# A change to a kernel

A Trainium2 kernel in raw Bass. Each change is traced through the code before it is run; then its result is given, and at the end why.

## The inputs

From the reference program:

~~~python
D_MODEL = 1024
BATCH = 1
SEQ = 256
DEPTH = 2
N_MIXERS = 3
N_HEADS = 8
HEAD_DIM = D_MODEL // N_HEADS
ROT_DIM = HEAD_DIM // 4
ROPE_THETA = 500000.0
MOBA_BLOCK = 256
MOBA_TOPK = 3
Q_CHUNK = 16
POOL_WINDOWS = (2, 4, 8, 16)
N_POOL_GROUPS = len(POOL_WINDOWS)
POOL_GROUP_DIM = D_MODEL // N_POOL_GROUPS
CONV_WIDTH = 3
D_FF = 4 * D_MODEL
NORM_EPS = 1e-6
NEG_INF = -1e30
CHUNK = 64
N_A_LAYERS = DEPTH // 2
N_B_LAYERS = DEPTH - N_A_LAYERS
MLA_HEADS = 8
Q_LORA = 384
KV_LORA = 256
NOPE_DIM = 128
ROPE_DIM = 64
V_DIM = 128
ROPE_THETA_2 = 10000.0
Q_BLOCK = 128
B_HEADS = 16
B_HEAD_DIM = 64
LEFT_CHUNKS = 8
BAND = (LEFT_CHUNKS + 1) * CHUNK
MAX_REL = 256
REL_TABLE = MAX_REL + CHUNK
D_FF_2 = -(-8 * D_MODEL // (3 * 256)) * 256
EPS = 1e-6
_drawn_inputs = setup_inputs
def setup_inputs(seed=0):
    out = dict(first_inputs(seed))
    for name, value in second_inputs(seed + 1).items():
        if name != "x":
            out[name + "_2"] = value
    return out
def setup_inputs(seed=0):
    import zlib
    import numpy as np
    out = dict(_drawn_inputs(seed))
    spreads = {}
    factors = {'norm_mix': 4.478, 'mla_g_q_2': 4.225, 'b_rel_table_2': 3.767}
    for name, (base, spread) in spreads.items():
        noise = np.random.default_rng([zlib.crc32(name.encode()), seed]).standard_normal(out[name].shape)
        drawn = base * np.exp(spread * noise) if base else spread * noise
        out[name] = __import__('jax').numpy.asarray(drawn.astype(out[name].dtype))
    for name, factor in factors.items():
        out[name] = (out[name] * factor).astype(out[name].dtype)
    return out
~~~

## The kernel

This version passes the check below. Parts that the changes do not touch are left out, as marked.

~~~python
from contextlib import ExitStack
import concourse.bass as bass
from concourse import mybir
F32 = mybir.dt.float32
F32R = mybir.dt.float32r
I32 = mybir.dt.int32
ALU = mybir.AluOpType
ACT = mybir.ActivationFunctionType
P = 128
T = 256
TT = T // P
D = 1024
KT = D // P
DFF1 = 4 * D
DFF2 = 2816
W = 2048
SLOTS = 4
HALF = 512
FC = 256
EPS = 1e-6
# ... lines 21 to 29 left out
H1, HD1, ROT1 = 8, 128, 16
QL, KVL, ROT2 = 384, 256, 32
REL = 320
C_IDENT = 0
# ... lines 34 to 36 left out
C_BAND = C_CHUNKED + T
C_ONES = C_BAND + 4 * 3 * P
NCONST = C_ONES + P
CHUNKS = []
def plan():
    def add(kind, n, width=W):
        first = len(CHUNKS)
# ... lines 44 to 46 left out
        first = len(CHUNKS)
# ... lines 48 to 54 left out
        first = len(CHUNKS)
# ... lines 56 to 61 left out
    at = {}
# ... lines 63 to 79 left out
AT = plan()
# ... lines 81 to 103 left out
NORMS = ["mix0", "mlp0", "mix1", "mlp1", "final", "pre0", "lora", "post0", "fpre0", "fpost0",
         "kvsrc", "post1", "fpre1", "fpost1"]
NORM = {name: i for i, name in enumerate(NORMS)}
def two_blocks(nc, a, out):
    with ExitStack() as ctx:
        def sb(name, shape, dt=F32):
            return ctx.enter_context(nc.sbuf_tensor(name, shape, dt))
        def sem(name):
            return ctx.enter_context(nc.semaphore(name))
# ... lines 113 to 116 left out
        xs = sb("xs", [P, TT, D])
        junk = sb("junk", [P, D])
        act_hi = sb("act_hi", [P, KT, T], F32R)
        act_lo = sb("act_lo", [P, KT, T], F32R)
        rows = sb("rows", [P, ROW_SLOTS, D])
        const = sb("const", [P, NCONST])
        arena = sb("arena", [P, 8192])
# ... lines 124 to 129 left out
        NA = ROT1 + ROT2
        ang = sb("ang", [P, TT, NA])
        turns = sb("turns", [P, TT, NA])
        red = sb("red", [P, TT, NA])
        red2 = sb("red2", [P, TT, NA])
        cos = sb("cos", [P, TT, NA])
# ... lines 136 to 148 stand in the diff
        relu = arena[:, 0:512]
        hf = arena[:, 512:1024]
        gate = arena[:, 1024:1536]
        bias = arena[:, 0:2048].rearrange("p (a n) -> p a n", a=8)
        probs = sb("probs", [P, 3, 3 * P])
        probsT = sb("probsT", [P, 2, 3 * P])
        V = xs
        V2 = arena[:, 2048:4096].rearrange("p (t n) -> p t n", t=TT)
        ident = const[:, C_IDENT:C_IDENT + P]
# ... lines 158 to 160 left out
        ps = ctx.enter_context(nc.psum_tensor("ps", [P, 8 * HALF], F32))
        def bank(b, lo=0, hi=HALF):
            return ps[:, b * HALF + lo:b * HALF + hi]
# ... lines 164 to 166 left out
        w_used = sem("w_used")
        row_loaded = [sem(f"row_loaded{s}") for s in range(ROW_SLOTS)]
        first_row_loaded = sem("first_row_loaded")
        row_used = sem("row_used")
# ... lines 171 to 182 left out
        x_ready = sem("x_ready")
        squares = sem("squares")
        var_ready = sem("var_ready")
        root_ready = sem("root_ready")
        xs_ready = sem("xs_ready")
        turned = sem("turned")
        act_hi_ready = sem("act_hi_ready")
        act_lo_ready = sem("act_lo_ready")
        acc_part = sem("acc_part")
        pool_part = sem("pool_part")
        scale_ready = sem("scale_ready")
# ... lines 194 to 196 left out
        qkv_v = sem("qkv_copied_dve")
        roped = sem("roped")
        heads_turned = sem("heads_turned")
# ... lines 200 to 211 stand in the diff
        kn_copied = sem("kn_copied")
        v_copied = sem("v_copied")
        kT_copied = sem("kT_copied")
        vs_copied = sem("vs_copied")
        qT_copied = sem("qT_copied")
        class Ffn:
            def __init__(self, name, first):
                self.first = first
                self.scaled = sem(name + "_scaled")
                self.act_done = sem(name + "_act_done")
                self.h_done = sem(name + "_h_done")
                self.hi_done = sem(name + "_hi_done")
                self.lo_done = sem(name + "_lo_done")
# ... lines 225 to 230 stand in the diff
                self.normed = sem(name + "_normed")
                self.p_turned = sem(name + "_p_turned")
                self.p_copied = sem(name + "_p_copied")
                self.mixed = sem(name + "_mixed")
                self.o_hi = sem(name + "_o_hi")
                self.o_lo = sem(name + "_o_lo")
        mlp = [Ffn("mlp0", AT["mlp0"]), Ffn("mlp1", AT["mlp1"])]
        ffn = [Ffn("ffn0", AT["ffn0"]), Ffn("ffn1", AT["ffn1"])]
# ... lines 239 to 244 stand in the diff
                "pre1": 7, "fpre1": 8}
        XSR = {"mix0": 0, "mlp0": 1, "mix1": 2, "mlp1": 3, "pre0": 4, "lora": 5, "fpre0": 6,
               "kvsrc": 7, "pre1": 8, "fpre1": 9}
        ACTN = {"mix0": 0, "mlp0": 1, "mix1": 2, "mlp1": 3, "pre0": 4, "lora": 5, "fpre0": 6,
                "kvsrc": 7, "pre1": 8, "fpre1": 9}
        ACC = {"wo": 0, "mlp0": 1, "mlp1": 2, "mwo": 3, "ffn0": 4, "bwo": 5, "ffn1": 6}
# ... lines 251 to 257 stand in the diff
            return h, t, slice(h * HALF, (h + 1) * HALF)
        def act_quarter(acts, name, p):
            h, t, _ = quarter(name, p)
            return acts[:, 4 * h:4 * h + 4, t * P:(t + 1) * P]
# ... lines 262 to 267 stand in the diff
        w_down1 = a["mlp_w_down"].rearrange("l (n k p) f -> l n p k f", p=P, k=2)
        w_gate2 = a["ffn_w_gate_2"].rearrange("l (k p) (n f) -> l n p k f", p=P, f=FC)
        w_up2 = a["ffn_w_up_2"].rearrange("l (k p) (n f) -> l n p k f", p=P, f=FC)
# ... lines 271 to 315 left out
        def row(name, lo=0, hi=D):
            return rows[:, ROW[name] % ROW_SLOTS, lo:hi]
        def wait_row(eng, name):
            if name == "mix0":
                eng.wait_ge(first_row_loaded, 16)
            else:
                eng.wait_ge(row_loaded[ROW[name] % ROW_SLOTS], ROW_LANDED[name])
# ... lines 323 to 397 left out
        BOTH = "both token tiles"
        def norm_stat(name, t, what, lo=0, hi=1):
            n = 2 * NORM[name]
            return stat[:, what, n:n + 2, 0] if t is BOTH else stat[:, what, n + t, lo:hi]
        def squares_after(name, t):
            n = 2 * NORM[name] + t + 1
            if NORM[name] > NORM["lora"]:
                n += 2
            elif name == "lora":
                n += t + 1
            return n
# ... lines 409 to 467 left out
        def _(act):
# ... lines 469 to 479 left out
            def hi_before(c):
                while cursor[0] < NCH and PREV[cursor[0]] < c:
                    hi_next()
# ... lines 483 to 486 left out
            def sum_squares(name, t, src, width, col=0):
                nc.scalar.activation(junk[:, col * HALF:col * HALF + width], src, ACT.Square,
                                     accum_out=norm_stat(name, t, 0, col, col + 1)).then_inc(squares, 1)
            def root(name, t, width=1):
                count = 2 if t is BOTH else 1
                act.wait_ge(var_ready, 2 * NORM[name] + (2 if t is BOTH else t + 1))
                nc.scalar.activation(norm_stat(name, t, 2, 0, width), norm_stat(name, t, 1, 0, width),
                                     ACT.Sqrt).then_inc(root_ready, count)
            def stats(name):
                for t in range(TT):
                    act.wait_ge(x_ready, x_done(name, t))
                    if t:
                        act.wait_ge(squares, squares_after(name, 0))
                    sum_squares(name, t, x[:, t, :], D)
                root(name, BOTH)
            def copy_turned(name):
                for p in range(4):
                    act.wait_ge(turned, 4 * TURN[name] + p + 1)
                    nc.scalar.activation(act_quarter(act_hi, name, p), bank(4 + p).rearrange("p (k t) -> p k t", t=P),
                                         ACT.Copy).then_inc(act_hi_ready, 1)
            def attention(at, w_o):
                pairs = at.heads == 16
                for h in range(at.heads + 3):
# ... lines 510 to 515 left out
                    if 0 <= g < at.heads and (not pairs or g % 2):
                        act.wait_ge(at.mixed, g + 1)
                        k = g // 2 if pairs else g
                        nc.scalar.activation(act_hi[:, k, :], bank(7, 0, T), ACT.Copy).then_inc(at.o_hi, 1)
                    if h < at.heads:
                        act.wait_ge(at.maxed, h + 1)
                        for t in range(TT):
# ... lines 523 to 529 stand in the diff
                        preload(ACT.Sqrt)
                    if due(cursor[0], w_o, h, at.heads):
                        hi_next()
            def mlp_layer(f, layer):
                n0 = f.first
                def head(i, first):
                    act.wait_ge(w_used, n0 + 1 if first else i * 2 + n0)
# ... lines 537 to 539 left out
                def tail(i, first, last=False):
                    act.wait_ge(f.h_done, i + 1)
                    if not first and not last:
                        act.wait_ge(w_used, i * 2 + (n0 + 1))
# ... lines 544 to 619 left out
            for b in range(4):
                act.wait_ge(pooled, b + 1)
                nc.scalar.activation(act_hi[:, 2 * b:2 * b + 2, :].rearrange("p k t -> p (k t)"), bank(4 + b),
                                     ACT.Copy).then_inc(act_hi_ready, 1)
            hi_before(AT["pool"])
            copy_turned("mlp1")
# ... lines 626 to 674 stand in the diff
            copy_turned("fpre0")
            stats("fpre0")
            preload(ACT.Silu)
            ffn_layer(ffn[0])
            hi_before(ffn[0].first + 32)
# ... lines 680 to 683 left out
            act.wait_ge(diagonal_ready, 2 * SPREAD["kvsrc"] + 2)
            for n in range(2):
                c = AT["kvv"] + 2 * n
                hi_before(c + 1)
                act.wait_ge(w_used, c + 2)
                nc.scalar.activation(V2[:, 0, n * HALF:(n + 1) * HALF], bank(2 * n), ACT.Copy,
                                     scale=norm_stat("kvsrc", 0, 6)).then_inc(vs_copied, 1)
# ... lines 691 to 701 left out
        def _(dve):
            cursor = [0]
            links = [0]
            def link(ins):
                links[0] += 1
                ins.then_inc(chain, 1)
                dve.wait_ge(chain, links[0])
# ... lines 709 to 712 left out
            def lo_before(c):
                while cursor[0] < NCH and PREV[cursor[0]] < c:
                    lo_next()
# ... lines 716 to 719 left out
            def mean_square(name, t, widths=(D,), before=None):
                dve.wait_ge(squares, squares_after(name, 1 if t is BOTH else t))
                for i, w in enumerate(widths):
                    ins = nc.vector.tensor_scalar(norm_stat(name, t, 1, i, i + 1), norm_stat(name, t, 0, i, i + 1),
                                                  norm_stat(before, t, 4) if before else 1.0 / w, EPS,
                                                  ALU.mult, ALU.add)
                ins.then_inc(var_ready, 2 if t is BOTH else 1)
# ... lines 727 to 742 left out
            def scaled(dst, src, name, t, gain, col=0):
                return nc.vector.scalar_tensor_tensor(out=dst, in0=src, scalar=norm_stat(name, t, 6, col, col + 1),
                                                      in1=gain, op0=ALU.mult, op1=ALU.mult)
            def norm(name):
                inverse_root(name, BOTH)
                wait_row(dve, name)
                for p in range(4):
                    h, t, cols = quarter(name, p)
# ... lines 751 to 764 left out
            def late_roots(name, square=False):
                inverse_root(name, BOTH)
                if square:
                    link(nc.vector.tensor_tensor(norm_stat(name, BOTH, 4), norm_stat(name, BOTH, 6),
                                                 norm_stat(name, BOTH, 6), ALU.mult))
                else:
                    dve.sem_inc(scale_ready, 2)
            def gained(name, p):
# ... lines 773 to 784 stand in the diff
                for p in range(4):
                    dve.wait_ge(act_hi_ready, 4 * ACTN[name] + p + 1)
                    nc.vector.tensor_tensor(act_quarter(act_lo, name, p), bank(4 + p).rearrange("p (k t) -> p k t", t=P),
                                            act_quarter(act_hi, name, p).bitcast(F32), ALU.subtract)\
                        .then_inc(act_lo_ready, 1)
            def residual(done, acc, scales=None, then=None):
                for p in range(4):
                    h, t, cols = quarter(then, p)
                    dve.wait_ge(*((acc_part, 3 * acc + p + 1) if p < 3 else (w_used, done)))
                    part = bank(2 * t + h)
                    if scales:
                        ins = nc.vector.scalar_tensor_tensor(out=x[:, t, cols], in0=part,
                                                             scalar=norm_stat(scales, t, 4),
                                                             in1=x[:, t, cols], op0=ALU.mult, op1=ALU.add)
                    else:
                        ins = nc.vector.tensor_tensor(x[:, t, cols], x[:, t, cols], part, ALU.add)
                    ins.then_inc(x_ready, 1)
                    if then:
                        gained(then, p)
            def post(name, before=None, then=None):
                wait_row(dve, name)
                for t in range(TT):
# ... lines 807 to 809 left out
                    for h in range(2):
                        cols = slice(h * HALF, (h + 1) * HALF)
# ... lines 812 to 817 left out
            def rope(src, dst, c, s, n, tmp):
                x1, x2 = src
                y1, y2 = dst
                nc.vector.tensor_tensor(tmp[0], x1, c, ALU.mult)
                nc.vector.tensor_tensor(tmp[1], x2, s, ALU.mult)
                nc.vector.tensor_tensor(tmp[2], x2, c, ALU.mult)
                link(nc.vector.tensor_tensor(tmp[3], x1, s, ALU.mult))
                nc.vector.tensor_tensor(y1, tmp[0], tmp[1], ALU.subtract)
                return nc.vector.tensor_tensor(y2, tmp[2], tmp[3], ALU.add)
            def attention(at, masks, w_o):
                pairs = at.heads == 16
                for h in range(at.heads + 4):
                    if h < at.heads:
# ... lines 831 to 833 left out
                        for t in range(TT):
                            lo, hi = (0, P) if t == 0 else (P, 3 * P)
                            ins = nc.vector.tensor_tensor_reduce(
# ... lines 837 to 844 stand in the diff
                        c = at.col + 2 * g
                        link(nc.vector.reciprocal(soft[:, 3, c:c + 2], soft[:, 2, c:c + 2]))
                        for t in range(TT):
                            lo, hi = (0, P) if t == 0 else (P, 3 * P)
                            ins = nc.vector.tensor_scalar(probs[:, g % 3, lo:hi], probs[:, g % 3, lo:hi],
# ... lines 850 to 852 left out
                    if 0 <= g < at.heads and (not pairs or g % 2):
                        k = g // 2 if pairs else g
                        dve.wait_ge(at.o_hi, k + 1)
                        nc.vector.tensor_tensor(act_lo[:, k, :], bank(7, 0, T), act_hi[:, k, :].bitcast(F32),
                                                ALU.subtract).then_inc(at.o_lo, 1)
                    if h and due(cursor[0], w_o, h - 1, at.heads):
                        lo_next()
            def hidden_lo(f, i, last=False):
                hi, lo = (last_hhi, last_hlo) if last else (hhi, hlo)
                dve.wait_ge(f.hi_done, i + 1)
# ... lines 863 to 869 stand in the diff
                    if not first:
                        dve.wait_ge(f.lo_done, i)
                    nc.vector.tensor_tensor(hf, relu, relu, ALU.mult).then_inc(f.h_done, 1)
                lo_before(n0)
# ... lines 874 to 876 left out
                with dve.Fori(0, (NM - 2) // 2) as n:
                    for u in range(2):
                        i = n * 2 + 1 + u
                        square(i)
                        for m in (3 + 2 * u + extra, 4 + 2 * u + extra):
# ... lines 882 to 887 stand in the diff
            def ffn_layer(f, name):
                n0 = f.first
                def scale_gate(i, value, first=False):
                    dve.wait_ge(w_used, value)
                    if not first:
                        dve.wait_ge(f.act_done, i)
                    nc.vector.tensor_tensor(by_token(gate), by_token(bank(4)), scales_2, ALU.mult)\
                        .then_inc(f.scaled, 1)
                def gated(i, value, first=False):
                    dve.wait_ge(f.act_done, i + 1)
                    dve.wait_ge(w_used, value)
                    if not first:
                        dve.wait_ge(f.lo_done, i)
                    nc.vector.tensor_tensor(hf, relu, bank(5), ALU.mult).then_inc(f.h_done, 1)
# ... lines 902 to 954 left out
            for n in range(6):
# ... lines 956 to 960 left out
                if n < 4:
                    dve.wait_ge(qkv_v, n + 1)
                    dve.wait_ge(qkv_a, n + 1)
                    v4 = qk_tok[:, :, n * HALF:(n + 1) * HALF].rearrange("p t (h d) -> p t h d", d=HD1)
                    halves = (v4[:, :, :, 0:ROT1], v4[:, :, :, ROT1:2 * ROT1])
                    tmp = [rope_tmp[:, q, 0:TT * 4 * ROT1].rearrange("p (t h d) -> p t h d", t=TT, d=ROT1)
# ... lines 967 to 979 left out
            for b in range(4):
                dve.wait_ge(act_hi_ready, 4 * ACTN["mix1"] + b + 1)
                nc.vector.tensor_tensor(act_lo[:, 2 * b:2 * b + 2, :].rearrange("p k t -> p (k t)"), bank(4 + b),
                                        act_hi[:, 2 * b:2 * b + 2, :].rearrange("p k t -> p (k t)").bitcast(F32),
                                        ALU.subtract).then_inc(act_lo_ready, 1)
            lo_before(AT["pool"])
            wait_row(dve, "pool_scale")
            for p in range(4):
                h, t, cols = quarter("mlp1", p)
                dve.wait_ge(*((pool_part, p + 1) if p < 3 else (w_used, AT["pool"] + 1)))
                link(nc.vector.tensor_tensor(xs[:, t, cols], bank(2 * t + h), row("pool_scale")[:, cols], ALU.mult))
                nc.vector.tensor_tensor(x[:, t, cols], x[:, t, cols], xs[:, t, cols], ALU.add).then_inc(x_ready, 1)
                gained("mlp1", p)
# ... lines 993 to 1063 stand in the diff
            split_turned("fpre0")
            diagonals("fpre0")
            ffn_layer(ffn[0], "fpre0")
            lo_before(ffn[0].first + 32)
# ... lines 1068 to 1070 left out
            dve.wait_ge(turned, 4 * TURN["kvsrc"] + 4)
# ... lines 1072 to 1074 left out
            for j in range(4):
                lo_before(AT["kvk"] + j)
                dve.wait_ge(w_used, AT["kvk"] + j + 1)
# ... lines 1078 to 1102 left out
        def _(pe):
            def wait_chunk(value):
                pe.wait_ge(lo_ready, value)
            def product(dst, left, right, start, stop, **kw):
                nc.tensor.matmul(dst, lhsT=left[0], rhs=right[0], start=start, stop=False, **kw)
                nc.tensor.matmul(dst, lhsT=left[0], rhs=right[1], start=False, stop=False, **kw)
                return nc.tensor.matmul(dst, lhsT=left[1], rhs=right[0], start=False, stop=stop, **kw)
            def slot(c):
                s = SLOT[c]
                return (whi[:, s, :], wlo[:, s, :])
            def cols(w, lo, hi):
# ... lines 1114 to 1123 stand in the diff
                    for k in range(k0, k1):
                        ins = nc.tensor.transpose(bank(4 + p, (k - k0) * P, (k - k0 + 1) * P),
                                                  xs[:, t, k * P:(k + 1) * P], ident)
                    ins.then_inc(turned, 1)
            def wait_acts(name, count=4):
                pe.wait_ge(act_lo_ready, 4 * ACTN[name] + count)
# ... lines 1130 to 1325 left out
            for n, (h, t) in enumerate(QUARTERS):
# ... lines 1327 to 1333 left out
                ins.then_inc(pool_part if n < 3 else w_used, 1)
# ... lines 1335 to 1337 left out
            for t in range(TT):
                for j in range(4):
                    c = AT["wa"] + j
                    wait_chunk(c + 1)
                    if j % 2 == 0:
# ... lines 1343 to 1395 stand in the diff
                    for k in range(2):
                        vals = tuple(w[:, k * D:(k + 1) * D].rearrange("p (h d) -> p h d", d=256)[:, :, 128:256]
# ... lines 1398 to 1405 stand in the diff
                nc.tensor.matmul(o, lhsT=qT[:, h, t * P:(t + 1) * P], rhs=kT[:, h, keys(t)], start=True, stop=False)
                lo = 64 * (h % 2)
                return nc.tensor.matmul(o, lhsT=qrT[lo:lo + 64, h // 2, t * P:(t + 1) * P],
                                        rhs=krT[lo:lo + 64, keys(t)], start=False, stop=True)
# ... lines 1410 to 1413 left out
            for j in range(4):
# ... lines 1415 to 1418 left out
                tiles_out(slot(c), 4 + j % 2, "kvsrc" if j == 0 else None).then_inc(w_used, 1)
# ... lines 1420 to 1438 left out
                tiles_out(slot(c), 4 + j % 2, "pre1" if j == 0 else None).then_inc(w_used, 1)
# ... lines 1440 to 1466 left out
        at = C_BAND + g * 3 * P
# ... lines 1468 to 1490 left out
~~~

## The check

Each version is built for the chip and then run in the instruction-level simulator with its race detector on. The run must end, and the outputs must be finite and agree with the reference within bounds. A version can fail by a data race, a semaphore race, a deadlock, NaN or inf, wrong values, a read of memory that it has not written, or a refusal by the build. The simulator fills memory that was never written with NaN and refuses most reads of bytes that still belong to an earlier tile.

## Change 1, to the kernel above

~~~diff
--- before.py
+++ after.py
@@ -136,13 +136,14 @@
         sin = sb("sin", [P, TT, NA])
         stat = sb("stat", [P, 7, 2 * len(NORMS), 2])
         scale_row = sb("scale_row", [P, T])
+        q_scale = sb("q_scale", [P, 2, TT])
         table = sb("table", [P, 10])
         soft = sb("soft", [P, 4, 2 * (8 + 8 + 16)])
         qk_tok = arena[:, 0:4096].rearrange("p (t n) -> p t n", t=TT)
         qT = arena[:, 4096:6144].rearrange("p (h t) -> p h t", t=T)
         kT = arena[:, 6144:8192].rearrange("p (h t) -> p h t", t=T)
         rope_tmp = junk[:, 0:1024].rearrange("p (a n) -> p a n", a=4)
-        lora = arena[:, 0:1408].rearrange("p (t n) -> p t n", t=TT)
+        key_row = arena[:, 0:512].rearrange("p (a t) -> p a t", a=2)
         qr_tok = arena[:, 1408:2432].rearrange("p (t n) -> p t n", t=TT)
         qrT = arena[:, 2432:3456].rearrange("p (h t) -> p h t", t=T)
         krT = arena[:, 3456:3712]
@@ -200,12 +201,13 @@
         heads_copied = sem("heads_copied")
         pooled = sem("pooled")
         acc_wa = sem("acc_wa")
-        lora_a = sem("lora_copied_act")
-        lora_v = sem("lora_copied_dve")
+        key_diagonals = sem("key_diagonals")
+        key_rows_made = sem("key_rows_made")
+        key_rows_copied = sem("key_rows_copied")
+        kr_scaled = sem("kr_scaled")
         kr_copied = sem("kr_copied")
         kr_roped = sem("kr_roped")
         qn_copied = sem("qn_copied")
-        qr_copied = sem("qr_copied")
         qr_turned = sem("qr_turned")
         qr_roped = sem("qr_roped")
         qrT_copied = sem("qrT_copied")
@@ -225,6 +227,7 @@
         class Attn:
             def __init__(self, name, heads, scale, first_col):
                 self.heads, self.scale, self.col = heads, scale, first_col
+                self.by_row = None
                 self.scored = sem(name + "_scored")
                 self.maxed = sem(name + "_maxed")
                 self.exped = sem(name + "_exped")
@@ -239,6 +242,7 @@
         moba = Attn("moba", 8, 128.0 ** -0.5, 0)
         mla = Attn("mla", 8, 192.0 ** -0.5, 16)
         chk = Attn("chk", 16, 64.0 ** -0.5, 32)
+        mla.by_row = q_scale
         XR = {"mix0": 0, "mlp0": 1, "mix1": 2, "mlp1": 3, "final": 4, "pre0": 5, "fpre0": 6,
               "kvsrc": 7, "pre1": 7, "fpre1": 8}
         TURN = {"mix0": 0, "mlp0": 1, "mlp1": 2, "pre0": 3, "lora": 4, "fpre0": 5, "kvsrc": 6,
@@ -251,7 +255,8 @@
         BY_QUARTERS = ("mlp0", "mix1", "mlp1", "final", "pre0")
         def x_done(name, t):
             return 4 * XR[name] + (3 + t if name in BY_QUARTERS else 2 * (t + 1))
-        BY_TILES = ("fpre0", "kvsrc", "pre1", "fpre1")
+        BY_TILES = ("lora", "fpre0", "kvsrc", "pre1", "fpre1")
+        TAKEN_AT = {"pre0": "final"}
         SPREAD = {"fpre0": 0, "kvsrc": 1, "fpre1": 2}
         def quarter(name, p):
             h, t = (p % 2, p // 2) if name in BY_TILES else (p // 2, p % 2)
@@ -262,6 +267,10 @@
         def by_token(ap):
             return ap.rearrange("p (f t) -> p f t", t=T)
         scales_2 = scale_row[:, :].unsqueeze(1).broadcast_to([P, 2, T])
+        key_scales_2 = key_row[:, 0, :].unsqueeze(1).broadcast_to([P, 2, T])
+        def lora_acc(t, lo, hi):
+            at = (2 * t + 1) * HALF - 352
+            return ps[:, at + lo:at + hi]
         block = ctx.enter_context(nc.Block())
         w_qkv = a["attn_w_qkv"][0].rearrange("(h k p) (n f) -> h n p k f", h=2, p=P, f=HALF)
         w_up1 = a["mlp_w_up"].rearrange("l (k p) (n f) -> l n p k f", p=P, f=FC)
@@ -523,7 +532,8 @@
                             lo, hi = (0, P) if t == 0 else (P, 3 * P)
                             c = at.col + 2 * h + t
                             nc.scalar.activation(probs[:, h % 3, lo:hi], probs[:, h % 3, lo:hi], ACT.Exp,
-                                                 bias=soft[:, 1, c:c + 1], scale=at.scale,
+                                                 bias=soft[:, 1, c:c + 1],
+                                                 scale=at.scale if at.by_row is None else at.by_row[:, 0, t:t + 1],
                                                  accum_out=soft[:, 2, c:c + 1])\
                                 .then_inc(at.exped, 1)
                     if h == at.heads - 1:
@@ -626,49 +636,65 @@
             stats("mlp1")
             mlp_layer(mlp[1], 1)
             hi_before(mlp[1].first + 31)
+            copy_turned("pre0")
+            hi_before(AT["wa"])
             stats("final")
-            copy_turned("pre0")
-            stats("pre0")
-            hi_before(AT["wa"])
-            act.wait_ge(scale_ready, 4)
+            for t in range(TT):
+                act.wait_ge(x_ready, x_done("pre0", t))
+                act.wait_ge(squares, squares_after("pre0", t) - 1)
+                sum_squares("pre0", t, x[:, t, :], D)
+            root("pre0", 0)
+            root("pre0", 1)
+            def lora_squares(t):
+                act.wait_ge(squares, squares_after("lora", t) - 2)
+                sum_squares("lora", t, lora_acc(t, 0, QL), QL, 0)
+                sum_squares("lora", t, lora_acc(t, QL, QL + KVL), KVL, 1)
+            def copy_lora(t):
+                act.wait_ge(turned, 4 * TURN["lora"] + 2 * t + 1)
+                nc.scalar.activation(act_hi[:, 0:4, t * P:(t + 1) * P],
+                                     bank(4 + 2 * t).rearrange("p (k t) -> p k t", t=P), ACT.Copy)\
+                    .then_inc(act_hi_ready, 1)
+                act.wait_ge(turned, 4 * TURN["lora"] + 2 * t + 2)
+                nc.scalar.activation(act_hi[:, 4, t * P:(t + 1) * P], bank(5 + 2 * t, 0, P), ACT.Copy)\
+                    .then_inc(act_hi_ready, 1)
+                nc.scalar.activation(krT[:, t * P:(t + 1) * P], bank(5 + 2 * t, P, 2 * P), ACT.Copy)\
+                    .then_inc(kr_copied, 1)
             act.wait_ge(acc_wa, 1)
-            nc.scalar.activation(lora[:, 0, :], ps[:, HALF - 352:HALF + 352], ACT.Copy, scale=norm_stat("pre0", 0, 6)).then_inc(lora_a, 1)
-            for t in range(TT):
-                act.wait_ge(*((lora_v, 1) if t else (lora_a, 1)))
-                sum_squares("lora", t, lora[:, t, 0:QL], QL, 0)
-                sum_squares("lora", t, lora[:, t, QL:QL + KVL], KVL, 1)
-                root("lora", t, 2)
-                if t == 0:
-                    hi_before(AT["wa"] + 2)
+            lora_squares(0)
+            hi_before(AT["wa"] + 1)
+            copy_lora(0)
+            hi_before(AT["wa"] + 2)
+            act.wait_ge(w_used, AT["wa"] + 4)
+            lora_squares(1)
+            copy_lora(1)
+            act.wait_ge(var_ready, 2 * NORM["lora"] + 2)
+            nc.scalar.activation(stat[:, 2, 2 * NORM["lora"]:2 * NORM["lora"] + 2, :],
+                                 stat[:, 1, 2 * NORM["lora"]:2 * NORM["lora"] + 2, :], ACT.Sqrt)\
+                .then_inc(root_ready, 2)
             preload(ACT.Exp)
-            for t in range(TT):
-                act.wait_ge(turned, 4 * TURN["lora"] + t + 1)
-                nc.scalar.activation(act_hi[:, 0:4, t * P:(t + 1) * P],
-                                     bank(4 + t).rearrange("p (k t) -> p k t", t=P), ACT.Copy)\
-                    .then_inc(act_hi_ready, 1)
-            for t in range(TT):
-                act.wait_ge(turned, 4 * TURN["lora"] + t + 3)
-                nc.scalar.activation(act_hi[:, 4, t * P:(t + 1) * P], bank(6 + t, 0, P), ACT.Copy)\
-                    .then_inc(act_hi_ready, 1)
-                nc.scalar.activation(krT[:, t * P:(t + 1) * P], bank(6 + t, P, 2 * P), ACT.Copy)\
-                    .then_inc(kr_copied, 1)
-            for j in range(2):
-                c = AT["uq"] + j
-                hi_before(c)
-                act.wait_ge(w_used, c + 1)
+            def copy_q(j, b0):
+                act.wait_ge(w_used, AT["uq"] + j + 1)
                 for b in range(2):
                     h = 4 * j + 2 * b
-                    nc.scalar.activation(qT[:, h:h + 2, :].rearrange("p h t -> p (h t)"), bank((0, 6)[j] + b),
+                    nc.scalar.activation(qT[:, h:h + 2, :].rearrange("p h t -> p (h t)"), bank(b0 + b),
                                          ACT.Copy).then_inc(qn_copied, 1)
+            def copy_values(j):
+                act.wait_ge(w_used, AT["ukv"] + j + 1)
+                for t in range(TT):
+                    nc.scalar.activation(V[:, t, j * HALF:(j + 1) * HALF], bank(2 + t), ACT.Copy,
+                                         scale=norm_stat("lora", t, 6, 1, 2)).then_inc(v_copied, 1)
+            hi_before(AT["uqr"])
+            hi_before(AT["uqr"] + 1)
+            copy_q(0, 2)
+            hi_before(AT["uq"] + 1)
+            copy_q(1, 6)
+            act.wait_ge(root_ready, 2 * NORM["lora"] + 2)
+            act.wait_ge(key_diagonals, 4)
+            copy_values(0)
             copy_qr(act, 0)
             copy_qr(act, 1)
-            for j in range(2):
-                c = AT["ukv"] + j
-                hi_before(c)
-                act.wait_ge(w_used, c + 1)
-                for b in range(2):
-                    nc.scalar.activation(kT[:, 4 * j + 2 * b:4 * j + 2 * b + 2, :].rearrange("p h t -> p (h t)"),
-                                         bank(b), ACT.Copy).then_inc(kn_copied, 1)
+            hi_before(AT["uq"] + 2)
+            copy_values(1)
             attention(mla, AT["mwo"])
             hi_before(AT["mwo"] + 2)
             post_stats(act, sum_squares, root, "post0", AT["mwo"] + 4, ACC["mwo"])
@@ -773,12 +799,14 @@
                 h, t, cols = quarter(name, p)
                 if p == 0:
                     wait_row(dve, name)
-                dve.wait_ge(x_ready, 4 * XR[name] + p + 1 if name in BY_QUARTERS + BY_TILES else x_done(name, t))
+                level = TAKEN_AT.get(name, name)
+                dve.wait_ge(x_ready, 4 * XR[level] + p + 1 if name in BY_QUARTERS + BY_TILES else x_done(name, t))
                 nc.vector.tensor_tensor(xs[:, t, cols], x[:, t, cols], row(name)[:, cols], ALU.mult)\
                     .then_inc(xs_ready, 1)
                 if p == 3:
                     dve.wait_ge(xs_ready, 4 * XSR[name] + 4)
-                    release_row()
+                    if name not in TAKEN_AT:
+                        release_row()
             def release_row():
                 dve.sem_inc(row_used, 1)
             def split_turned(name):
@@ -837,8 +865,12 @@
                                 probs[:, h % 3, lo:hi], bank(4 + h % 2, lo, hi), mask[t],
                                 1.0, MIN32, ALU.add, ALU.max, soft[:, 0, c + t:c + t + 1])
                         link(ins)
-                        nc.vector.tensor_scalar(soft[:, 1, c:c + 2], soft[:, 0, c:c + 2], -at.scale, None,
-                                                ALU.mult).then_inc(at.maxed, 1)
+                        if at.by_row is None:
+                            nc.vector.tensor_scalar(soft[:, 1, c:c + 2], soft[:, 0, c:c + 2], -at.scale, None,
+                                                    ALU.mult).then_inc(at.maxed, 1)
+                        else:
+                            nc.vector.tensor_tensor(soft[:, 1, c:c + 2], soft[:, 0, c:c + 2], at.by_row[:, 1, :],
+                                                    ALU.mult).then_inc(at.maxed, 1)
                     g = h - 1
                     if 0 <= g < at.heads:
                         dve.wait_ge(at.exped, 2 * g + 2)
@@ -863,7 +895,7 @@
                 nc.vector.tensor_tensor(lo[:, :, :].rearrange("p k t -> p (k t)"), hf,
                                         hi[:, :, :].rearrange("p k t -> p (k t)").bitcast(F32),
                                         ALU.subtract).then_inc(f.lo_done, 1)
-            def mlp_layer(f):
+            def mlp_layer(f, between=None):
                 n0 = f.first
                 def square(i, first=False):
                     dve.wait_ge(f.act_done, i + 1)
@@ -882,6 +914,8 @@
                             lo_part(SLOT[n0 + m], W, n * 4 + (n0 + m + 1))
                         hidden_lo(f, i)
                 cursor[0] = n0 + 31 + extra
+                if between:
+                    between()
                 square(NM - 1)
                 hidden_lo(f, NM - 1, True)
                 lo_before(n0 + 2 * (NM - 1))
@@ -993,71 +1027,115 @@
             release_row()
             split_turned("mlp1")
             late_roots("mlp1", square=True)
-            mlp_layer(mlp[1])
+            def both_gains():
+                wait_row(dve, "final")
+                wait_row(dve, "pre0")
+                link(nc.vector.tensor_tensor(row("pre0"), row("pre0"), row("final"), ALU.mult))
+            mlp_layer(mlp[1], both_gains)
             lo_before(mlp[1].first + 31)
-            residual(mlp[1].first + 32, ACC["mlp1"], "mlp1")
-            wait_row(dve, "final")
+            residual(mlp[1].first + 32, ACC["mlp1"], "mlp1", then="pre0")
+            split_turned("pre0")
+            lo_before(AT["wa"])
             inverse_root("final", BOTH)
+            link(nc.vector.tensor_tensor(norm_stat("final", BOTH, 4), norm_stat("final", BOTH, 6),
+                                         norm_stat("final", BOTH, 6), ALU.mult))
+            link(nc.vector.tensor_scalar(norm_stat("final", BOTH, 4), norm_stat("final", BOTH, 4), 1.0 / D, None,
+                                         ALU.mult))
             for p in range(4):
                 h, t, cols = quarter("pre0", p)
-                scaled(x[:, t, cols], x[:, t, cols], "final", t, row("final")[:, cols]).then_inc(x_ready, 1)
-                gained("pre0", p)
-            release_row()
-            split_turned("pre0")
-            late_roots("pre0")
-            lo_before(AT["wa"])
-            wait_row(dve, "lora")
+                nc.vector.tensor_tensor(x[:, t, cols], x[:, t, cols], row("final")[:, cols], ALU.mult)\
+                    .then_inc(x_ready, 1)
+            dve.wait_ge(x_ready, 4 * XR["pre0"] + 4)
+            dve.sem_inc(row_used, 2)
+            mean_square("pre0", 0, before="final")
+            mean_square("pre0", 1, before="final")
             for t in range(TT):
-                if t == 1:
-                    lo_before(AT["wa"] + 2)
-                    dve.wait_ge(w_used, AT["wa"] + 4)
-                    nc.vector.tensor_scalar(lora[:, 1, :], ps[:, D + HALF - 352:D + HALF + 352],
-                                            norm_stat("pre0", 1, 6), None, ALU.mult).then_inc(lora_v, 1)
-                dve.wait_ge(*((lora_v, 1) if t else (lora_a, 1)))
-                inverse_root("lora", t, (QL, KVL))
-                scaled(xs[:, t, 0:QL], lora[:, t, 0:QL], "lora", t, row("lora", 0, QL), 0)
-                link(scaled(xs[:, t, QL:QL + KVL], lora[:, t, QL:QL + KVL], "lora", t, row("lora", QL, QL + KVL), 1))
-                if t == 1:
-                    dve.sem_inc(xs_ready, 1)
+                inverse_root("pre0", t, mean=False, before="final")
+                link(nc.vector.tensor_tensor(norm_stat("pre0", t, 4, 0, 1), norm_stat("pre0", t, 6),
+                                             norm_stat("pre0", t, 6), ALU.mult))
+                link(nc.vector.tensor_scalar(norm_stat("pre0", t, 4, 1, 2), norm_stat("pre0", t, 4, 0, 1), 1.0 / KVL,
+                                             None, ALU.mult))
+                link(nc.vector.tensor_scalar(norm_stat("pre0", t, 4, 0, 1), norm_stat("pre0", t, 4, 0, 1), 1.0 / QL,
+                                             None, ALU.mult))
+            for t in range(TT):
+                link(nc.vector.tensor_scalar(x[:, t, :], x[:, t, :], norm_stat("final", t, 6), None, ALU.mult))
+            def lora_gained(t):
+                nc.vector.tensor_tensor(xs[:, t, 0:QL + KVL], lora_acc(t, 0, QL + KVL), row("lora", 0, QL + KVL),
+                                        ALU.mult).then_inc(xs_ready, 1)
                 k0 = QL + KVL
                 tmp = [junk[:, D - (q + 1) * ROT2:D - q * ROT2] for q in range(4)]
-                link(rope((lora[:, t, k0:k0 + ROT2], lora[:, t, k0 + ROT2:k0 + 2 * ROT2]),
+                link(rope((lora_acc(t, k0, k0 + ROT2), lora_acc(t, k0 + ROT2, k0 + 2 * ROT2)),
                           (xs[:, t, k0:k0 + ROT2], xs[:, t, k0 + ROT2:k0 + 2 * ROT2]),
                           cos[:, t, ROT1:NA], sin[:, t, ROT1:NA], ROT2, tmp))
-                nc.vector.tensor_copy(xs[:, t, k0 + 64:k0 + 128], xs[:, t, k0:k0 + 64])\
-                    .then_inc(xs_ready, 1 if t == 0 else 2)
+                nc.vector.tensor_copy(xs[:, t, k0 + 64:k0 + 128], xs[:, t, k0:k0 + 64]).then_inc(xs_ready, 1)
+            def split_lora(t):
+                for p, (k0, k1) in ((2 * t, (0, 4)), (2 * t + 1, (4, 5))):
+                    dve.wait_ge(act_hi_ready, 4 * ACTN["lora"] + p + 1)
+                    nc.vector.tensor_tensor(
+                        act_lo[:, k0:k1, t * P:(t + 1) * P],
+                        bank(4 + p, 0, (k1 - k0) * P).rearrange("p (k t) -> p k t", t=P),
+                        act_hi[:, k0:k1, t * P:(t + 1) * P].bitcast(F32), ALU.subtract)\
+                        .then_inc(act_lo_ready, 1)
+            wait_row(dve, "lora")
+            dve.wait_ge(acc_wa, 1)
+            lora_gained(0)
+            lo_before(AT["wa"] + 1)
+            split_lora(0)
+            lo_before(AT["wa"] + 2)
+            dve.wait_ge(w_used, AT["wa"] + 4)
+            lora_gained(1)
+            dve.wait_ge(xs_ready, 4 * XSR["lora"] + 4)
             release_row()
-            for p in range(4):
-                h, t, _ = quarter("lora", p)
-                k0, k1 = (4, 5) if h else (0, 4)
-                dve.wait_ge(act_hi_ready, 4 * ACTN["lora"] + p + 1)
-                if h:
-                    dve.wait_ge(kr_copied, t + 1)
-                nc.vector.tensor_tensor(
-                    act_lo[:, k0:k1, t * P:(t + 1) * P],
-                    bank(4 + p, 0, (k1 - k0) * P).rearrange("p (k t) -> p k t", t=P),
-                    act_hi[:, k0:k1, t * P:(t + 1) * P].bitcast(F32), ALU.subtract)\
-                    .then_inc(act_lo_ready, 1)
+            split_lora(1)
+            def lora_stat(k):
+                return stat[:, k, 2 * NORM["lora"]:2 * NORM["lora"] + 2, :]
+            dve.wait_ge(squares, squares_after("lora", 1))
+            link(nc.vector.tensor_tensor(lora_stat(1), lora_stat(0),
+                                         stat[:, 4, 2 * NORM["pre0"]:2 * NORM["pre0"] + 2, :], ALU.mult))
+            nc.vector.tensor_scalar(lora_stat(1), lora_stat(1), EPS, None, ALU.add).then_inc(var_ready, 2)
             lo_before(AT["uqr"])
+            dve.wait_ge(root_ready, 2 * NORM["lora"] + 2)
+            link(nc.vector.reciprocal(lora_stat(3), lora_stat(2)))
+            link(nc.vector.tensor_tensor(lora_stat(4), lora_stat(3), lora_stat(3), ALU.mult))
+            link(nc.vector.tensor_tensor(lora_stat(5), lora_stat(4), lora_stat(1), ALU.mult))
+            link(nc.vector.tensor_scalar(lora_stat(5), lora_stat(5), -0.5, 1.5, ALU.mult, ALU.add))
+            link(nc.vector.tensor_tensor(lora_stat(5), lora_stat(5), lora_stat(3), ALU.mult))
+            for t in range(TT):
+                ins = nc.vector.tensor_scalar(norm_stat("lora", t, 6, 0, 2), norm_stat("lora", t, 5, 0, 2),
+                                              norm_stat("pre0", t, 6), None, ALU.mult)
+            link(ins)
+            nc.vector.tensor_scalar(q_scale[:, 0, :], norm_stat("lora", BOTH, 6), mla.scale, None, ALU.mult)
+            nc.vector.tensor_scalar(q_scale[:, 1, :], norm_stat("lora", BOTH, 6), -mla.scale, None, ALU.mult)
+            for t in range(TT):
+                nc.vector.tensor_scalar(probs[:, t, 0:P], ident, norm_stat("lora", t, 6, 1, 2), None, ALU.mult)\
+                    .then_inc(key_diagonals, 1)
+                nc.vector.tensor_scalar(probs[:, t, P:2 * P], ident, norm_stat("pre0", t, 6), None, ALU.mult)\
+                    .then_inc(key_diagonals, 1)
+            def rope_queries(t):
+                v4 = qr_tok[:, t, :].rearrange("p (h d) -> p h d", d=64)
+                u4 = bank(t).rearrange("p (h d) -> p h d", d=64)
+                tmp = [rope_tmp[:, q, :].rearrange("p (h d) -> p h d", d=ROT2) for q in range(4)]
+                link(rope((u4[:, :, 0:ROT2], u4[:, :, ROT2:64]), (v4[:, :, 0:ROT2], v4[:, :, ROT2:64]),
+                          cos[:, t, ROT1:NA].unsqueeze(1).broadcast_to([P, 8, ROT2]),
+                          sin[:, t, ROT1:NA].unsqueeze(1).broadcast_to([P, 8, ROT2]), ROT2, tmp))
             dve.wait_ge(w_used, AT["uqr"] + 1)
-            for t in range(TT):
-                link(nc.vector.tensor_copy(qr_tok[:, t, :], bank(2 + t)))
-            dve.sem_inc(qr_copied, 1)
-            lo_before(AT["uq"])
-            for t in range(TT):
-                v4 = qr_tok[:, t, :].rearrange("p (h d) -> p h d", d=64)
-                halves = (v4[:, :, 0:ROT2], v4[:, :, ROT2:64])
-                tmp = [rope_tmp[:, q, :].rearrange("p (h d) -> p h d", d=ROT2) for q in range(4)]
-                link(rope(halves, halves, cos[:, t, ROT1:NA].unsqueeze(1).broadcast_to([P, 8, ROT2]),
-                          sin[:, t, ROT1:NA].unsqueeze(1).broadcast_to([P, 8, ROT2]), ROT2, tmp))
+            rope_queries(0)
+            lo_before(AT["uqr"] + 1)
+            rope_queries(1)
             dve.sem_inc(qr_roped, 1)
+            dve.wait_ge(key_rows_made, 1)
+            nc.vector.tensor_copy(key_row[:, :, :].rearrange("p a t -> p (a t)"), bank(5))\
+                .then_inc(key_rows_copied, 1)
             lo_before(AT["uq"] + 1)
+            dve.wait_ge(key_rows_copied, 1)
+            nc.vector.tensor_tensor(krT, krT, key_row[:, 1, :], ALU.mult).then_inc(kr_scaled, 1)
             for j in range(2):
-                c = AT["ukv"] + j
-                lo_before(c)
-                dve.wait_ge(w_used, c + 1)
-                for t in range(TT):
-                    nc.vector.tensor_copy(V[:, t, j * HALF:(j + 1) * HALF], bank(2 + t)).then_inc(v_copied, 1)
+                dve.wait_ge(w_used, AT["ukv"] + j + 1)
+                for b in range(2):
+                    nc.vector.tensor_tensor(kT[:, 4 * j + 2 * b:4 * j + 2 * b + 2, :], by_token(bank(6 * j + b)),
+                                            key_scales_2, ALU.mult).then_inc(kn_copied, 1)
+                if j == 0:
+                    lo_before(AT["uq"] + 2)
             attention(mla, lambda h: (chunked[:, P:T], chunked), AT["mwo"])
             lo_before(AT["mwo"] + 2)
             post("post0", None, "fpre0")
@@ -1114,10 +1192,10 @@
                 return (w[0][:, lo:hi], w[1][:, lo:hi])
             def acts(k, lo=0, hi=T):
                 return (act_hi[:, k, lo:hi], act_lo[:, k, lo:hi])
-            def turn(name, blocks=((0, 4), (4, 8))):
+            def turn(name, blocks=((0, 4), (4, 8)), parts=range(4)):
                 if name == "mix0":
                     pe.wait_ge(const_loaded, 16)
-                for p in range(4):
+                for p in parts:
                     h, t, _ = quarter(name, p)
                     pe.wait_ge(xs_ready, 4 * XSR[name] + p + 1)
                     k0, k1 = blocks[h]
@@ -1343,53 +1421,53 @@
                         wait_acts("pre0", 2 + j)
                     for k in range(2):
                         for b, (lo, hi) in enumerate(((0, 352), (352, 704))):
-                            at = (2 * t + 1) * HALF + (b - 1) * 352
-                            ins = product(ps[:, at:at + 352], acts(2 * j + k, t * P, (t + 1) * P),
+                            ins = product(lora_acc(t, lo, hi), acts(2 * j + k, t * P, (t + 1) * P),
                                           cols(slot(c), k * 704 + lo, k * 704 + hi),
                                           start=j == 0 and k == 0, stop=j == 3 and k == 1, skip_group_check=True)
                     if t == 1:
                         ins.then_inc(w_used, 1)
+                        if j == 1:
+                            turn("lora", blocks=((0, 4), (4, 6)), parts=(0, 1))
                 if t == 0:
                     ins.then_inc(acc_wa, 1)
-            turn("lora", blocks=((0, 4), (4, 6)))
-            wait_acts("lora")
-            pe.wait_ge(kr_copied, 2)
-            pe.wait_ge(lora_a, 1)
-            pe.wait_ge(lora_v, 1)
+            turn("lora", blocks=((0, 4), (4, 6)), parts=(2, 3))
             c = AT["uqr"]
             wait_chunk(c + 1)
+            pe.wait_ge(squares, squares_after("lora", 0))
             for t in range(TT):
+                wait_acts("lora", 2 * t + 2)
                 for k in range(3):
-                    ins = product(bank(2 + t), acts(k, t * P, (t + 1) * P),
+                    ins = product(bank(t), acts(k, t * P, (t + 1) * P),
                                   cols(slot(c), k * HALF, (k + 1) * HALF), start=k == 0, stop=k == 2)
             ins.then_inc(w_used, 1)
+            pe.wait_ge(kr_copied, 2)
+            pe.wait_ge(squares, squares_after("lora", 1))
             for j in range(2):
                 c = AT["uq"] + j
                 wait_chunk(c + 1)
                 for h in range(4):
                     for k in range(3):
                         at = k * HALF + h * P
-                        ins = product(bank((0, 6)[j] + h // 2, (h % 2) * T, (h % 2 + 1) * T),
+                        ins = product(bank((2, 6)[j] + h // 2, (h % 2) * T, (h % 2 + 1) * T),
                                       cols(slot(c), at, at + P), acts(k), start=k == 0, stop=k == 2)
                 ins.then_inc(w_used, 1)
+            pe.wait_ge(key_diagonals, 4)
+            for n in range(2):
+                for t in range(TT):
+                    ins = nc.tensor.matmul(bank(5, n * T + t * P, n * T + (t + 1) * P),
+                                           lhsT=const[:, C_ONES:C_ONES + P], rhs=probs[:, t, n * P:(n + 1) * P],
+                                           start=True, stop=True)
+            ins.then_inc(key_rows_made, 1)
             pe.wait_ge(qr_roped, 1)
-            for j in range(4):
-                for t in range(TT):
-                    ins = nc.tensor.transpose(bank(4 + j // 2, (j % 2) * T + t * P, (j % 2) * T + (t + 1) * P),
-                                              qr_tok[:, t, j * P:(j + 1) * P], ident)
-                if j % 2:
-                    ins.then_inc(qr_turned, 1)
             for j in range(2):
                 c = AT["ukv"] + j
                 wait_chunk(c + 1)
-                pe.wait_ge(qn_copied, 2)
-                pe.wait_ge(qr_copied, 1)
+                pe.wait_ge(qn_copied, 2 * j + 2)
                 if j:
-                    pe.wait_ge(kn_copied, 2)
                     pe.wait_ge(v_copied, 2)
                 for h in range(4):
                     for k in range(2):
-                        product(bank(h // 2, (h % 2) * T, (h % 2 + 1) * T),
+                        product(bank(6 * j + h // 2, (h % 2) * T, (h % 2 + 1) * T),
                                 cols(slot(c), k * D + h * 256, k * D + h * 256 + 128), acts(3 + k),
                                 start=k == 0, stop=k == 1)
                 for t in range(TT):
@@ -1398,8 +1476,17 @@
                                      for w in slot(c))
                         ins = product(bank(2 + t), acts(3 + k, t * P, (t + 1) * P), vals, start=k == 0, stop=k == 1)
                 ins.then_inc(w_used, 1)
-            pe.wait_ge(qn_copied, 4)
+                if j == 0:
+                    pe.wait_ge(key_rows_copied, 1)
+                    for q in range(4):
+                        for t in range(TT):
+                            ins = nc.tensor.transpose(
+                                bank(4 + q // 2, (q % 2) * T + t * P, (q % 2) * T + (t + 1) * P),
+                                qr_tok[:, t, q * P:(q + 1) * P], ident)
+                        if q % 2:
+                            ins.then_inc(qr_turned, 1)
             pe.wait_ge(qrT_copied, 2)
+            pe.wait_ge(kr_scaled, 1)
             pe.wait_ge(kn_copied, 4)
             pe.wait_ge(v_copied, 4)
             def mla_score(h, t, o):
~~~

### Trace

1. Hunks in order.
- Buffers: `q_scale` is added (16 B per partition), `key_row` is arena 0:512, and `lora` goes.
- Semaphores: `key_diagonals`, `key_rows_made`, `key_rows_copied` and `kr_scaled` come; `lora_a`, `lora_v` and `qr_copied` go.
- `Attn.by_row` is added; "lora" joins BY_TILES; `TAKEN_AT` and `lora_acc` (banks 0 to 3) are added.
- ACT: per-row Exp scale, new pre0/lora/copy order, values moved to ACT.
- DVE: `gained` level, per-row maximum, `between` in the MLP, late final/pre0 scales, lora statistics, diagonals, query rope and key scaling.
- PE: split `turn`, banks (0,1), (2,3), (6,7) and 5, transposes inside the ukv loop.

2. Is `lora_acc` within banks? For t=0 the start is 512-352=160, so the two matmuls cover 160:512 and 512:864. For t=1 they cover 1184:1536 and 1536:1888. Each matmul stays in one bank, with its own start flag there.

3. Do the gain rows hold what is read? `both_gains` waits for both rows and links the product into `row("pre0")`; `row("final")` stays intact for the later x multiply. `gained("pre0", p)` waits x_ready 16+p+1, met by the residual increment just before it. It skips the release, and `sem_inc(row_used, 2)` follows x_ready 24, after every reader. The row loader's lines are left out, so its queue position cannot be checked.

4. Does x change under ACT? `stats("final")` reads x and DVE multiplies x after `inverse_root("final", BOTH)`, which needs ACT's root. ACT's pre0 squares wait x_ready 23 and 24. The last x scaling follows `mean_square("pre0", 1, ...)`, which waits squares 12. Closed.

5. Are the counts right? Squares are 10 after final, 11 and 12 after pre0, 14 and 16 after lora. `squares_after("lora", 0)` is 13+1=14 and for t=1 it is 14+2=16. `lora_squares` waits 12 and 14. var_ready reaches 12 after pre0, then 14, the value ACT awaits; root_ready does the same.

6. Is the algebra kept? Stat 4 of final is r²/D, so pre0's variance is that of the scaled x. Stat 4 of pre0 becomes s²/QL and s²/KVL, multiplied into raw squares, and EPS is added afterwards. Stat 6 of lora is the inverse root times pre0's scale. Queries take column 0 through `q_scale`; values take column 1; nope keys take key_row 0; rope keys take key_row 1, pre0's scale. The maximum is multiplied by the negative scale, and Exp uses the positive one. The body of `inverse_root` with `before` is left out; its use assumes that stat 6 includes final's scale.

7. Does the early turn overwrite live acts? At t=1, j=1 PE turns parts 0 and 1 into banks 4 and 5. ACT writes act_hi[:, 0:5, 0:128], while the remaining wa matmuls read columns 128:256. All t=0 products precede on PE. For t=1 the turn follows every wa product. xs_ready reaches 21 and 22 for parts 0 and 1, then 23 and 24. Closed by the column ranges.

8. Are xs and junk safe? `lora_gained(0)` follows acc_wa, hence PE's pre0 transposes. Its rope scratch is junk 896:1024; the lora squares write 0:384 and 512:768. `rope_queries` uses all of junk after DVE waited squares 16. V writes to xs wait w_used ukv+1, after all lora transposes.

9. PE writes against PSUM readers:
- uqr writes banks 0 and 1 after squares 14 and the gained reads (through act_lo_ready).
- uq j=0 writes banks 2 and 3 after squares 16; part 2 of the turn already waited for DVE's first t=1 product, and part 3 for its rope.
- uq j=1 writes 6 and 7 after lora acts 4 and kr_copied 2.
- Key rows write bank 5 after the same waits.
- ukv j=0 writes 0 and 1 after qr_roped, 2 and 3 after qn_copied 2. ukv j=1 writes 6 and 7 after qn_copied 4, 2 and 3 after v_copied 2.
- The query transposes into 4 and 5 wait key_rows_copied.
Each pair closes.

10. Are the key rows sound? probs slots 0 and 1 hold four diagonals; four increments meet the wait of 4. The ones-matmul gives every partition scale[t], in columns 0:256 for n=0 and 256:512 for n=1, matching `[a, t]`. DVE reads bank 5 after key_rows_made. krT has no direct wait on kr_copied from DVE, but PE waited kr_copied 2 before producing key_rows_made, so it is ordered. The first attention write to probs follows that wait too.

11. Can it lock? `w_used` for wa rises at t=1. j=0 gives wa+1 and j=1 gives wa+2 before the turn, so ACT's `hi_before(AT["wa"] + 1)` is met. DVE's `lora_gained(0)` needs acc_wa and the `lora` row. ACT's squares and copy for t=1 need w_used wa+4 and DVE's xs writes. DVE needs lora act_hi 4 before var_ready, and ACT supplies it earlier. At uqr, DVE has already split four replacements by `lo_before(AT["uqr"])`. In ukv, ACT does values 0, query copies, hi, values 1; PE's transposes need key_rows_copied, which DVE makes before needing ukv. No cycle shows.

12. Two engines reading one bank: ACT `sum_squares("lora", 0, lora_acc(0, 0, QL), ...)` and DVE `lora_gained(0)` both start from acc_wa and read banks 0 and 1. No wait separates them. At t=1 banks 2 and 3 repeat this. The removed `dve.wait_ge(kr_copied, t + 1)` formerly held DVE's read of the bank's first 128 columns behind ACT's krT read; `split_lora` has no such wait. The Trainium skill's PSUM page says two engines reading one bank and quadrant together raise PSUM_COLLISION, reads against reads included. On silicon this is a real fault. The bytes are only read, though, so a detector based on conflicting accesses has no write to report. Whether the simulator tests read pairs is not shown.

13. Are operands legal? Every DVE product on PSUM has one PSUM input and one SBUF input. No GpSimd instruction or DMA is added on PSUM. Scale operands are [P, 1]. q_scale is written before the DVE `maxed` increments that ACT awaits. The growth is small.

14. Ranking: the read pairs of step 12 are the only unclosed access and would surface as B if the check counts them. Left-out row loading and `inverse_root` carry smaller risk. The riskiest data access, krT scaled by DVE, closes by PE's `pe.wait_ge(kr_copied, 2)` before key_rows_made. Every write is ordered, so the forecast leans to a pass, with a substantial share left for a bank conflict.

Verdict before the run: it passes the check (chance of passing: 60 in 100).

### Result

The version failed with a data race.

~~~text
PsumBankConflict: PSUM bank conflict (core 0): DVE READ(ps) and the earlier Activation READ(ps) both use PSUM bank 0, partitions 0-31, and nothing orders them: the earlier instruction is Activation instruction #238 and engine DVE is only synchronized with Activation instructions through #237.
Prior Instruction I-892 : ACT Activation wait:S[squares]>=12 out=[dt.float32@junk_set:[[1024, 128], [1, 384]], dt.float32@stat_set+24:[[392, 128], [1, 1]]] in=[dt.float32@ps_set+160:[[4096, 128], [1, 384]], 0, 1, 0] func=ActivationFunctionType.Square  update:S[squares]++1
Current Instruction I-1986 : DVE TensorTensor wait:S[acc_wa]>=1 out=[dt.float32@xs_set:[[2048, 128], [1, 640]]] in=[dt.float32@ps_set+160:[[4096, 128], [1, 640]], dt.float32@rows_set+1024:[[3072, 128], [1, 640]]] op=AluOpType.mult  update:S[xs_ready]++1
~~~

## Trying a fix

Step 12 found it: I-892, the Square over `lora_acc(0, 0, QL)` at `squares` 12, against I-1986, the gain product released by `acc_wa` 1, both in bank 0. DVE must wait for 14, and 16 at t=1; `split_lora` needs `kr_copied` back.

~~~diff
--- before.py
+++ after.py
@@ -1061,4 +1061,5 @@
                 link(nc.vector.tensor_scalar(x[:, t, :], x[:, t, :], norm_stat("final", t, 6), None, ALU.mult))
             def lora_gained(t):
+                dve.wait_ge(squares, squares_after("lora", t))
                 nc.vector.tensor_tensor(xs[:, t, 0:QL + KVL], lora_acc(t, 0, QL + KVL), row("lora", 0, QL + KVL),
                                         ALU.mult).then_inc(xs_ready, 1)
@@ -1071,4 +1072,6 @@
             def split_lora(t):
                 for p, (k0, k1) in ((2 * t, (0, 4)), (2 * t + 1, (4, 5))):
+                    if p % 2:
+                        dve.wait_ge(kr_copied, t + 1)
                     dve.wait_ge(act_hi_ready, 4 * ACTN["lora"] + p + 1)
                     nc.vector.tensor_tensor(
~~~

Both Squares of a tile now finish before DVE reads its banks, and the krT copy finishes before DVE reads bank 5 or 7. ACT reaches counts 14 and 16 without needing that tile's DVE product, and the krT copy needs only the transposes, so no cycle appears. The uncounted increments come later on ACT. The risk is a second fault in left-out lines, such as row loading or `inverse_root`; it looks smaller than the cure. Chance of passing: 80 in 100.

The patched version passed the check.

The pass confirms that the bank 0 pair is ordered and that no hidden fault stopped this check; the patched version was not run on a chip. The waits cure the fault by order and keep the direct PSUM reads. What goes is the overlap of each tile's ACT squares with its DVE gain product. No other printed place needs the same repair. No run tested the `kr_copied` wait alone, so its need rests on the code.

## Why change 1 failed

The deciding rule comes from the message, and the Trainium skill's PSUM page agrees: two engines may not use one bank and quadrant at once, reads against reads included.

Before the change, ACT alone copied token tile 0 out of PSUM and DVE alone tile 1. `lora_a` and `lora_v` ordered the later reads, which went to the SBUF tile `lora`.

A chip could be harmed where the two reads overlap in time: the page measures `PSUM_COLLISION` and wrong data in colliding reads (this kernel on a chip: not run).

The trace in hindsight. Step 12 found the exact pair and also the pair left by the removed `kr_copied` wait. It went wrong in its conclusion that "a detector based on conflicting accesses has no write to report", and step 14 then leaned to a pass. The simulator's check does count read against read, as the page cited in step 12 does.

Step 9's "Each pair closes" holds for the pairs that it lists, PE writes against readers, but it never compared readers with each other. Step 14's "Every write is ordered" repeats that limit.

The counts in step 5 (squares 12, 14, 16) and step 7 (`xs_ready` 21 to 24) recount correctly. The patched version also orders DVE's `split_lora` behind the ACT `krT` copy in banks 5 and 7. The message names only the pair in bank 0, so the other pairs of tile 0 in bank 1, the tile 1 repeat in banks 2 and 3 and the pair in banks 5 and 7 rest on the code alone.

To carry over. When a change drops an SBUF copy and lets two engines read a matmul result straight from PSUM, pair every reader with every other reader per bank and quadrant, and require readers on different engines to be ordered, by a wait or by a chain of waits through other engines, even though both only read.
